# Larger dense-tile edge moved to row dots (32 to 42 tokens, three parts), re-paced dot schedule, and late low halves shared between GpSimd and VectorE

A Trainium2 kernel in raw Bass, reviewed for correctness before it was run.

## The reference

~~~python
import jax, jax.numpy as jnp
from jax import lax
import numpy as np
D_MODEL = 1024
BATCH = 1
SEQ = 512
DEPTH = 1
MIX_WIDTH = D_MODEL
CONV_WIDTH = MIX_WIDTH // 2
CONV_GROUPS = 8
CONV_K = 3
HGRN_WIDTH = MIX_WIDTH - CONV_WIDTH
HGRN_HEAD_DIM = 128
HGRN_HEADS = HGRN_WIDTH // HGRN_HEAD_DIM
CHUNK = 64
IN_COLS = 3 * CONV_WIDTH + 4 * HGRN_WIDTH
N_MEM = 256
MEM_HEADS = 4
MEM_HEAD_DIM = D_MODEL // MEM_HEADS
PEER_HEADS = 8
PEER_N_KEYS = 128
PEER_N_EXPERTS = PEER_N_KEYS * PEER_N_KEYS
PEER_DK = 128
PEER_TOPK = 16
PEER_BLOCK = 128
EPS = 1e-6
kernel_name = "hymba_conv_hgrn2_memxattn_peer"
def rmsnorm(x, w):
    xf = x.astype(jnp.float32)
    y = xf * lax.rsqrt(jnp.mean(xf * xf, axis=-1, keepdims=True) + EPS)
    return (y * w.astype(jnp.float32)).astype(x.dtype)
def short_conv_mixer(b_gate, c_gate, v, conv_w):
    T = v.shape[1]
    u = c_gate * v
    up = jnp.pad(u, ((0, 0), (CONV_K - 1, 0), (0, 0)))
    y = up[:, 0:T] * conv_w[0]
    for j in range(1, CONV_K):
        y = y + up[:, j:j + T] * conv_w[j]
    return b_gate * y
def hgrn2_mixer(q, f, i, g, lb, norm_w):
    B, T, _ = q.shape
    H, Dh, C = HGRN_HEADS, HGRN_HEAD_DIM, CHUNK
    N = T // C
    f32 = jnp.float32
    qa = jax.nn.silu(q.astype(f32))
    fg = lb.astype(f32) + (1.0 - lb.astype(f32)) * jax.nn.sigmoid(f.astype(f32))
    k = 1.0 - fg
    logf = jnp.log(fg)
    def heads(a):
        return a.reshape(B, N, C, H, Dh).transpose(0, 3, 1, 2, 4)
    qh, kh, lh, vh = heads(qa), heads(k), heads(logf), heads(i.astype(f32))
    G = jnp.cumsum(lh, axis=3)
    G_last = G[:, :, :, -1:]
    q_dec = qh * jnp.exp(G)
    k_inv = kh * jnp.exp(-G)
    k_to_end = kh * jnp.exp(G_last - G)
    causal = jnp.tril(jnp.ones((C, C), dtype=bool))
    A = jnp.where(causal, jnp.einsum('bhnck,bhnsk->bhncs', q_dec, k_inv), 0.0)
    o_intra = jnp.einsum('bhncs,bhnsv->bhncv', A, vh)
    U = jnp.einsum('bhnck,bhncv->bhnkv', k_to_end, vh)
    decay = jnp.exp(G_last[:, :, :, 0])
    def step(S, xs):
        d_n, U_n = xs
        return d_n[..., None] * S + U_n, S
    S0 = jnp.zeros((B, H, Dh, Dh), f32)
    _, S_start = lax.scan(step, S0, (jnp.moveaxis(decay, 2, 0), jnp.moveaxis(U, 2, 0)))
    S_start = jnp.moveaxis(S_start, 0, 2)
    o = o_intra + jnp.einsum('bhnck,bhnkv->bhncv', q_dec, S_start)
    o = o.transpose(0, 2, 3, 1, 4).reshape(B, T, H, Dh)
    o = o * lax.rsqrt(jnp.mean(o * o, axis=-1, keepdims=True) + EPS)
    o = o.reshape(B, T, H * Dh) * norm_w.astype(f32) * jax.nn.silu(g.astype(f32))
    return o.astype(q.dtype)
def memory_cross_attention(h, mem_n, wq, wkv, wo):
    B, T, _ = h.shape
    M = mem_n.shape[1]
    q = (h @ wq).reshape(B, T, MEM_HEADS, MEM_HEAD_DIM)
    kv = mem_n @ wkv
    k = kv[..., :D_MODEL].reshape(B, M, MEM_HEADS, MEM_HEAD_DIM)
    v = kv[..., D_MODEL:].reshape(B, M, MEM_HEADS, MEM_HEAD_DIM)
    s = jnp.einsum('bthd,bmhd->bhtm', q, k).astype(jnp.float32) * (MEM_HEAD_DIM ** -0.5)
    p = jax.nn.softmax(s, axis=-1).astype(v.dtype)
    o = jnp.einsum('bhtm,bmhd->bthd', p, v).reshape(B, T, D_MODEL)
    return o @ wo
def peer_ffn(h, w_query, sub_keys, expert_down, expert_up):
    B, T, D = h.shape
    Ntok = B * T
    K = PEER_TOPK
    tokens = h.reshape(Ntok, D)
    q = (tokens @ w_query).reshape(Ntok, PEER_HEADS, 2, PEER_DK)
    s = jnp.einsum('nhpd,hpkd->nhpk', q, sub_keys).astype(jnp.float32)
    s_top, i_top = lax.top_k(s, K)
    cand = (s_top[:, :, 0, :, None] + s_top[:, :, 1, None, :]).reshape(Ntok, PEER_HEADS, K * K)
    cand_idx = (i_top[:, :, 0, :, None] * PEER_N_KEYS + i_top[:, :, 1, None, :]).reshape(Ntok, PEER_HEADS, K * K)
    best, pos = lax.top_k(cand, K)
    expert_idx = jnp.take_along_axis(cand_idx, pos, axis=-1)
    gate = jax.nn.softmax(best, axis=-1)
    nb = Ntok // PEER_BLOCK
    def block(args):
        xb, idx, gb = args
        u = jnp.take(expert_down, idx, axis=0)
        a = jax.nn.gelu(jnp.einsum('nd,nhkd->nhk', xb, u).astype(jnp.float32), approximate=False)
        w = (gb * a).astype(xb.dtype)
        v = jnp.take(expert_up, idx, axis=0)
        return jnp.einsum('nhk,nhkd->nd', w, v)
    out = lax.map(block, (tokens.reshape(nb, PEER_BLOCK, D),
                          expert_idx.reshape(nb, PEER_BLOCK, PEER_HEADS, K),
                          gate.reshape(nb, PEER_BLOCK, PEER_HEADS, K)))
    return out.reshape(B, T, D)
def setup_inputs(seed: int = 0) -> dict:
    key = jax.random.key(seed)
    ks = jax.random.split(key, 24)
    f32 = jnp.float32
    L, D = DEPTH, D_MODEL
    def nrm(k, shape, scale):
        return jax.random.normal(k, shape, f32) * scale
    def gain(k, shape):
        return 1.0 + 0.02 * jax.random.normal(k, shape, f32)
    return {
        "x": jax.random.normal(ks[0], (BATCH, SEQ, D), f32),
        "mem": jax.random.normal(ks[1], (BATCH, N_MEM, D), f32),
        "mix_norm_w": gain(ks[2], (L, D)),
        "w_in": nrm(ks[3], (L, D, IN_COLS), D ** -0.5),
        "conv_w": nrm(ks[4], (L, CONV_K, CONV_WIDTH), CONV_K ** -0.5),
        "conv_norm_w": gain(ks[5], (L, CONV_WIDTH)),
        "hgrn_lb_logits": 0.1 * jax.random.normal(ks[6], (L + 1, HGRN_WIDTH), f32),
        "hgrn_norm_w": gain(ks[7], (L, HGRN_WIDTH)),
        "w_out": nrm(ks[8], (L, MIX_WIDTH, D), MIX_WIDTH ** -0.5),
        "xattn_norm_w": gain(ks[9], (L, D)),
        "mem_norm_w": gain(ks[10], (L, D)),
        "wq_mem": nrm(ks[11], (L, D, D), D ** -0.5),
        "wkv_mem": nrm(ks[12], (L, D, 2 * D), D ** -0.5),
        "wo_mem": nrm(ks[13], (L, D, D), D ** -0.5),
        "ffn_norm_w": gain(ks[14], (L, D)),
        "peer_w_query": nrm(ks[15], (L, D, PEER_HEADS * 2 * PEER_DK), D ** -0.5),
        "peer_sub_keys": nrm(ks[16], (L, PEER_HEADS, 2, PEER_N_KEYS, PEER_DK), PEER_DK ** -0.5),
        "peer_down": nrm(ks[17], (L, PEER_N_EXPERTS, D), D ** -0.5),
        "peer_up": nrm(ks[18], (L, PEER_N_EXPERTS, D), 0.5),
        "final_norm_w": gain(ks[19], (D,)),
    }
def reference(x, mem, mix_norm_w, w_in, conv_w, conv_norm_w, hgrn_lb_logits, hgrn_norm_w, w_out,
              xattn_norm_w, mem_norm_w, wq_mem, wkv_mem, wo_mem, ffn_norm_w,
              peer_w_query, peer_sub_keys, peer_down, peer_up, final_norm_w):
    lb_all = jnp.cumsum(jax.nn.softmax(hgrn_lb_logits.astype(jnp.float32), axis=0), axis=0)
    cw, hw = CONV_WIDTH, HGRN_WIDTH
    for l in range(DEPTH):
        h = rmsnorm(x, mix_norm_w[l])
        proj = h @ w_in[l]
        b_gate = proj[..., 0:cw]
        c_gate = proj[..., cw:2 * cw]
        v_conv = proj[..., 2 * cw:3 * cw]
        o0 = 3 * cw
        q_h = proj[..., o0:o0 + hw]
        f_h = proj[..., o0 + hw:o0 + 2 * hw]
        i_h = proj[..., o0 + 2 * hw:o0 + 3 * hw]
        g_h = proj[..., o0 + 3 * hw:o0 + 4 * hw]
        y_conv = rmsnorm(short_conv_mixer(b_gate, c_gate, v_conv, conv_w[l]), conv_norm_w[l])
        y_hgrn = hgrn2_mixer(q_h, f_h, i_h, g_h, lb_all[l], hgrn_norm_w[l])
        x = x + jnp.concatenate([y_conv, y_hgrn], axis=-1) @ w_out[l]
        h = rmsnorm(x, xattn_norm_w[l])
        mem_n = rmsnorm(mem, mem_norm_w[l])
        x = x + memory_cross_attention(h, mem_n, wq_mem[l], wkv_mem[l], wo_mem[l])
        h = rmsnorm(x, ffn_norm_w[l])
        x = x + peer_ffn(h, peer_w_query[l], peer_sub_keys[l], peer_down[l], peer_up[l])
    return rmsnorm(x, final_norm_w)
_drawn_inputs = setup_inputs
def setup_inputs(seed=0):
    import zlib
    import numpy as np
    out = dict(_drawn_inputs(seed))
    spreads = {}
    factors = {'hgrn_lb_logits': 4.178,
     'hgrn_norm_w': 3.102,
     'xattn_norm_w': 6.272,
     'mem_norm_w': 5.1,
     'final_norm_w': 8.062,
     'ffn_norm_w': 7.712}
    for name, (base, spread) in spreads.items():
        noise = np.random.default_rng([zlib.crc32(name.encode()), seed]).standard_normal(out[name].shape)
        drawn = base * np.exp(spread * noise) if base else spread * noise
        out[name] = __import__('jax').numpy.asarray(drawn.astype(out[name].dtype))
    for name, factor in factors.items():
        out[name] = (out[name] * factor).astype(out[name].dtype)
    return out
~~~

## The kernel before

This version passed the check below.

Parts that the change does not touch are left out, as marked.

~~~python
from contextlib import ExitStack
import concourse.bass as bass
from concourse import mybir
F32 = mybir.dt.float32
F32R = mybir.dt.float32r
BF16 = mybir.dt.bfloat16
U32 = mybir.dt.uint32
ALU = mybir.AluOpType
ACT = mybir.ActivationFunctionType
AX_X = mybir.AxisListType.X
P = 128
D = 1024
KC = D // P
SEQ = 512
NT = SEQ // P
NM = 256
MT = NM // P
CW = 512
CC = CW // P
HH = 4
CH = 64
NCH = SEQ // CH
MH = 4
DH = D // MH
PH = 8
NK = 128
TK = 16
NEG = -3.0e38
EPS = 1e-6
RING = 4
FRONT = 84
RAW0, RAW = 68, 8
QPOS = RAW0 + RAW
USED = FRONT + RAW
ST = NT - 1
DT = NT - 1
DN = DT * P
TILES_LAST = (ST, 0, 1, 2)
CHOSEN = (DT - 1,) + tuple(range(DT - 1))
EXP_AT = (16, 32, 52)
TURN_AT = (20, 40, 60)
AHEAD = TURN_AT[-1]
TB = 8
STEPS = DN // TB
HOTS = 3
PER_GROUP = 6
GROUPS = STEPS // PER_GROUP
DURING = AHEAD + PER_GROUP * GROUPS
DCH = DN // CH
FAR = DCH - 1
GT = 4
PIECES = 8
PIECES_AT = (1, 1, 1, 1, 1, 1, 2, 0)
SLOTS = PH * TK
RING_A, RING_B, RING_C = 7, 4, 8
RING_U = 8
EDGE = 32
PARTS = P // EDGE
EDGE_SLOTS = SLOTS // PARTS
DE = DN - EDGE
E0, E_BASE = P - EDGE, P - 32
ROWS = SLOTS + EDGE_SLOTS
FIRST_EDGE = 44
GEL_AT, SPLIT_AT, LAST_TURN = 12, 20, 28
DOTS_SCORES = (3, 3, 3, 3)
DOTS_CAND = (1, 1, 1, 1)
DOTS_HOT = 6
DOTS_A = DT * (sum(DOTS_SCORES) + sum(DOTS_CAND) + DOTS_HOT)
DOTS_STEP = (0, 0) + (2,) * 10 + (1, 2, 2) * 12
DOTS_END = (1,) * 14
ROWS1, COLS2 = 3, 4
CANDS = ROWS1 * TK + (TK - ROWS1) * COLS2
UPPER = 0xFFFF0000
FIRST_GATHER = 0
KEEP = 16
SPILL = NK - KEEP
def row_stream():
    stream, own, edge = [], 0, 0
    for k in range(ROWS):
# ... lines 80 to 86 left out
STREAM = row_stream()
EDGE_DONE = FIRST_EDGE + EDGE_SLOTS
V_MIX, V_CONV, V_HGRN, V_LB0, V_LB1, V_ATT, V_MEM, V_FFN, V_CW = 0, 8, 12, 16, 20, 24, 32, 40, 48
NV = V_CW + 3 * CC
def build(nc, x_in, mem_in, vecs_in, final_in, ffn_in, front_w, keys_in, down_in, down_rows, up_in, out, gate_dram, hid_dram):
    ctx = ExitStack()
    with ctx:
        def sem(name):
            return ctx.enter_context(nc.semaphore(name))
        KB = 256
        with ExitStack() as over:
            def aliased(name, kb, shape, now):
                if kb > now:
                    over.enter_context(nc.sbuf_tensor(f"pad{kb}", [P, (kb - now) * KB], F32))
                return over.enter_context(nc.sbuf_tensor(name, [P] + shape, F32R))
# ... lines 102 to 120 left out
        kept = ctx.enter_context(nc.sbuf_tensor("kept", [P, 44 * KB], F32))
        under_w = ctx.enter_context(nc.sbuf_tensor("under_w", [P, 16 * KB], F32))
        arena = ctx.enter_context(nc.sbuf_tensor("arena", [P, int(147.5 * KB)], F32))
        psum = ctx.enter_context(nc.psum_tensor("psum", [P, 8, 512], F32))
# ... lines 125 to 154 left out
        KT = at(172, KC * NM, KC, NM)
        Vm = at(180, MT * D, MT, D)
        kk = at(92, HH * SEQ, HH, SEQ)
        G = at(100, HH * SEQ, HH, SEQ)
# ... lines 159 to 161 left out
        S = at(92, HH * NCH * P, HH, NCH, P)
# ... lines 163 to 170 left out
        class TopK:
            def __init__(self, lists, small, rows):
                self.cand = at(lists, PH * CANDS, PH, CANDS)
                self.onehot = at(lists + 8, PH * TK * TK // 2).bitcast(BF16).rearrange("p (m a r) -> p m a r", a=TK, r=2)
# ... lines 175 to 181 left out
                self.posf = at(small + 2, PH * TK).bitcast(BF16).rearrange("p (q m r) -> p q m r", q=2, r=2)
                self.ebest = at(small + 5.5, PH * TK, PH, TK)
                self.hk = at(small + 6, rows * P, rows, P)
        dense_k, sparse_k = TopK(108, 124, 5), TopK(184, 92, 2)
        hk = dense_k.hk
        esum = at(27.75, 16)
        hkT = at(132.5, 5 * DN // 2).bitcast(BF16).rearrange("p (a n r) -> p a n r", a=5, r=2)
        hid = [at(138, DE), at(204, DE)]
        hk_last, split_last = at(136.25, 2 * P, 2, P), at(26, 3 * P, 3, P)
        edge_idx, edge_dot, edge_gel = (at(137.25 + 0.125 * j, EDGE_SLOTS) for j in range(3))
        idx_last, edge_back = at(17, SLOTS), at(18, SLOTS)
        edge_h, own_h = (at(kb, KC * SEQ, KC, SEQ)[:, :, DN:SEQ] for kb in (60, 76))
        idx3, gate3, dot3, gel3, w3 = (at(23.5 + 0.5 * j, SLOTS) for j in range(5))
        ffn_row = at(180, D)
        rows_a = [at(184 + 4 * j if j < 5 else 152 + 4 * j, D) for j in range(RING_A)]
        rows_b = [at(116 + 4 * j, D) for j in range(RING_B)]
        rows_c = [at(kb, D) for kb in (28, 32, 36, 40, 68, 72, 156, 160)]
        h_row = psum[:, 6:8, :].rearrange("p a b -> p (a b)")
        h_chunks = psum[:, 6:8, :].rearrange("p a (k n) -> p (a k) n", k=KC // 2)
# ... lines 201 to 206 left out
        PAIRS = TB // 2
# ... lines 208 to 214 left out
        uraw = at(76, RING_U * D, RING_U, D)
        wraw = at(108, 4 * DN, 4, DN)
        gates = [at(kb, FAR * GT * CH, FAR, GT * CH) for kb in (116, 45, 50, 55)]
        hidr = at(60, 4 * DN, 4, DN)
        ld_mem, ld_vec, ld_fin, ld_last = (sem(n) for n in ("ld_mem", "ld_vec", "ld_fin", "ld_keys_and_ffn"))
        ld_x = [sem(f"ld_x{t}") for t in range(NT)]
        wt = [sem(f"weight_slot{s}") for s in range(RING)]
        block_used = sem("block_used")
        high_ready = sem("high_ready")
        low_ready = sem("low_ready")
        idx_ready = sem("idx_ready")
        ld_a = [sem(f"ld_down_rows_a{j}") for j in range(RING_A)]
        ld_b = [sem(f"ld_down_rows_b{j}") for j in range(RING_B)]
        ld_c = [sem(f"ld_up_rows{j}") for j in range(RING_C)]
        dot_done, gel3_ready, sparse_added = sem("dot_done"), sem("gel3_ready"), sem("sparse_added")
        up_high, up_low = sem("up_high"), sem("up_low")
        consts = sem("consts")
        class Norm:
            def __init__(self, name, src, dst, hT, tiles, gain, col, banks):
# ... lines 234 to 241 left out
        QB = (6, 7, 0, 1)
        SB = (0, 1, 2, 0)
        KEY_ORDER = (2, 3, 0, 1)
        PB = (0, 2, 4, 5, 0, 2, 4, 5, 0, 2, 0, 2)
# ... lines 246 to 256 left out
        MIXED, MIX_PRODUCTS = 2 * NT, NT + 1
# ... lines 258 to 261 left out
        KS = 4
# ... lines 263 to 277 left out
        class Steps:
            def __init__(self, eng, own):
                self.eng, self.own, self.n = eng, own, 0
            def put(self, ins):
                ins.then_inc(self.own, 1)
                self.n += 1
            def end(self):
                self.eng.wait_ge(self.own, self.n)
            def __call__(self, ins):
                self.put(ins)
                self.end()
        block = ctx.enter_context(nc.Block())
        def up_slot(u):
            return (u + RING_U // 2) % RING_U
        def kv_part(n):
            if n < 4:
                return [a[:, 2 * n:2 * n + 2, :] for a in (KT_half[0], KT, KT_half[1])]
            t, hf = (n - 4) % 2, (n - 4) // 2
            return [a[:, t, hf * 512:(hf + 1) * 512] for a in (Vm_half[0], Vm, Vm_half[1])]
        @block.sync
        def _(sp):
            def load_block(b, s):
                sp.dma_start(ring[:, s, :], front_w[bass.ds(b, 1)].rearrange("b p n -> (b p) n")).then_inc(wt[s], 16)
            def load_down(i, s):
                sp.dma_start(ring[:, s, :], down_in[bass.ds(i, 1)].rearrange("b p n -> (b p) n")).then_inc(wt[s], 16)
            for t in range(NT):
                sp.dma_start(x[:, t, :], x_in[t * P:(t + 1) * P, :]).then_inc(ld_x[t], 16)
# ... lines 305 to 320 left out
            def load_up(i, s):
                sp.dma_start(uraw[:, up_slot(s), :], up_in[bass.ds(i, 1)].rearrange("b p n -> (b p) n")).then_inc(ld_up[s], 16)
            def load_gates(i, s):
                sp.dma_start(gates[s], gate_dram[:, :, bass.ds(i * CH, GT * CH)]).then_inc(ld_gate[s], 16)
            def load_hid(i, s):
                sp.dma_start(hidr[:, s, 0:DE], hid_dram[bass.ds(i, 1)].rearrange("b p n -> (b p) n")).then_inc(ld_hid[s], 16)
            def block_of(u):
                return u + SPILL if u < KEEP else u - KEEP
            for g in range(4):
# ... lines 330 to 338 left out
                if g == 3:
                    for s in range(2):
                        sp.wait_ge(stored[s], 16 * PIECES * ((FAR + 1 - s) // 2))
                    sp.wait_ge(dot_done, ROWS)
                    load_gates(block_of(0), 0)
            sp.wait_ge(block_used, USED + NK)
# ... lines 345 to 382 left out
        def _(pool):
            step = Steps(pool, pool_step)
            nc.gpsimd.memset(eps, EPS).then_inc(consts, 1)
            nc.gpsimd.memset(ones, 1.0 / P).then_inc(consts, 1)
            step(nc.gpsimd.memset(ident, 0.0))
            nc.gpsimd.affine_select(out=ident, in_=ident, compare_op=ALU.not_equal, fill=1.0, base=0,
# ... lines 389 to 396 left out
            step(nc.gpsimd.memset(reset, 1.0))
            nc.gpsimd.memset(reset.rearrange("p (c t) -> p c t", t=CH)[:, :, 0:1], 0.0).then_inc(consts, 1)
            def low(b, s):
                pool.wait_ge(high_ready, b + 1)
                nc.gpsimd.tensor_tensor(w_low[:, s, :], ring[:, s, :], w_hi[:, s, :].bitcast(F32),
                                        ALU.subtract).then_inc(low_ready, 1)
            nc.gpsimd.memset(aT, 0.0).then_inc(consts, 1)
            def kv_low_part(n):
                pool.wait_ge(kv_high, n + 1)
                high, raw, lo = kv_part(n)
                nc.gpsimd.tensor_tensor(lo, raw, high.bitcast(F32), ALU.subtract).then_inc(kv_low, 1)
            with pool.Fori(0, 10) as r:
                for s in range(4):
# ... lines 410 to 419 left out
            def down_row(k):
                if k < DOTS_A:
                    slot, landed, ring, ahead = k % RING_A, ld_a, rows_a, RING_A
                else:
                    slot, landed, ring, ahead = (k - DOTS_A) % RING_B, ld_b, rows_b, RING_B
                if k - ahead >= (0 if k < DOTS_A else DOTS_A):
                    pool.wait_ge(dot_done, k - ahead + 1)
                edge, j = STREAM[k]
                if edge and j == 0:
                    pool.wait_ge(edge_moved, 2 * 16 * PARTS)
                nc.gpsimd.indirect_dma_start(ring[slot], None, down_rows, bass.IndirectOffsetOnAxis(
                    (edge_idx if edge else idx3)[:, j:j + 1].bitcast(U32), 0))\
                    .then_inc(landed[slot], 16)
            k = 0
            for i in range(AHEAD + 2):
                low(FRONT + i, i % 4)
                if i == FIRST_GATHER:
                    pool.wait_ge(idx_ready, 1)
                    while k < 5:
                        down_row(k)
                        k += 1
                if i == FIRST_GATHER + 1:
                    while k < RING_A:
                        if k == 5:
                            pool.wait_ge(pk_done, KS + 4 * DT)
                        down_row(k)
                        k += 1
                while k < DOTS_A and i > FIRST_GATHER and (k - RING_A) * (AHEAD - 8 - FIRST_GATHER) < (i - FIRST_GATHER - 1) * (DOTS_A - RING_A):
                    down_row(k)
                    k += 1
            pool.wait_ge(hk_ready, DT - 1)
            pool.wait_ge(hk_tr, DT - 1)
            while k < DOTS_A + RING_B:
                down_row(k)
                k += 1
            for i in range(AHEAD + 2, NK):
                low(FRONT + i, i % 4)
                for _ in range(DOTS_STEP[i - AHEAD] if i < DURING else DOTS_END[i - DURING] if i - DURING < len(DOTS_END) else ROWS):
                    if k < ROWS:
                        down_row(k)
                        k += 1
            assert k == ROWS
            up_rows = up_in.rearrange("b p n -> (b p) n")
            for k in range(SLOTS):
                if k < RING:
                    pool.wait_ge(block_used, USED + NK - RING + k + 1)
# ... lines 466 to 477 left out
        def _(act):
# ... lines 479 to 486 left out
            def root(u, t, n):
                step.end()
                cols = slice(u.col + t, u.col + t + n)
                step(nc.scalar.activation(ms[:, cols], ss[:, cols], ACT.Ln, scale=1.0 / D, bias=eps))
                nc.scalar.activation(rs[:, cols], ms[:, cols], ACT.Exp, scale=-0.5).then_inc(u.root, 1)
            def norm_tiles(u, landed, count):
                for t in range(u.tiles):
# ... lines 494 to 502 left out
            def high(b, s, landed):
                act.wait_ge(wt[s], landed)
                nc.scalar.activation(w_hi[:, s, :], ring[:, s, :], ACT.Copy).then_inc(high_ready, 1)
            def high_up(i, s, landed):
                act.wait_ge(ld_up[s], landed)
# ... lines 508 to 645 left out
            def attention_out(h):
                for c in range(2):
                    act.wait_ge(ao_done, 2 * h + c + 1)
                    nc.scalar.activation(hT_half[0][:, 2 * h + c, :], psum[:, 6 + c, :], ACT.Copy).then_inc(ao_high, 1)
            attention_exp(0)
            attention_exp(1)
# ... lines 652 to 675 left out
            act.wait_ge(ffns.ready, KC)
            nc.scalar.activation(hT_half[0][:, :, DN:SEQ], hT_s, ACT.Copy).then_inc(ffns.high, 1)
            def sparse_query_out(g):
                act.wait_ge(block_used, RAW0 + 4 * g + 4)
# ... lines 680 to 716 left out
            def early(i, s, landed, used, slot_free, done, first=False):
# ... lines 718 to 721 left out
                if slot_free is not None:
                    act.wait_ge(hid_stored[s % 2], slot_free)
                nc.scalar.activation(hid[s % 2], psum[:, 4 + s % 2, 0:DE], ACT.Gelu).then_inc(gelu_out, 1)
                act.wait_ge(gelu_out, done)
                act.dma_start(hid_dram[bass.ds(i, 1)].rearrange("b p n -> (b p) n"), hid[s % 2])\
                    .then_inc(hid_stored[s % 2], 16)
            def early_at(i):
                early(i, i % 4, 16 * ((USED + i + 2) // 4 + 1), USED + i + 1, 16 * (i // 2) if i > 1 else None, i + 3, i == 0)
            def early_tiles(i0, i1):
                with act.Fori(i0 // 4, i1 // 4) as r:
                    for s in range(4):
                        early(r * 4 + s, s, r * 16 + 16 * ((USED + s + 2) // 4 + 1), r * 4 + (USED + s + 1),
                              r * 32 + 16 * (s // 2), r * 4 + (s + 3))
            for i in range(4):
                early_at(i)
            for q in range(PARTS):
                early_at(4 + q)
                act.dma_start(edge_h[q * EDGE:(q + 1) * EDGE], hn[E0:P, DT - 1, :].rearrange("p (k n) -> p k n", k=KC))\
                    .then_inc(edge_moved, 16)
            def turned_out(t):
                here = slice(t * P // 2, (t + 1) * P // 2)
                nc.scalar.activation(hkT[:, 0:4, here, :], psum[:, 0, :].rearrange("p (a n r) -> p a n r", a=4, r=2), ACT.Copy)\
                    .then_inc(hkT_out, 1)
                nc.scalar.activation(hkT[:, 4, here, :], psum[:, 2, 0:P].rearrange("p (n r) -> p n r", r=2), ACT.Copy)\
                    .then_inc(hkT_out, 1)
            for n in range(DT):
                early_tiles((4 + PARTS, TURN_AT[0], TURN_AT[1])[n], EXP_AT[n])
                act.wait_ge(best_ready, n + 2)
                nc.scalar.activation(dense_k.ebest, dense_k.ebest, ACT.Exp).then_inc(e_ready, 1)
                if n == 0:
                    early_at(EXP_AT[0])
                    for q in range(PARTS):
                        if q < 3:
                            early_at(EXP_AT[0] + 1 + q)
                        if q == 0:
                            act.wait_ge(idx_ready, 2)
                        act.dma_start(edge_idx[q * EDGE:(q + 1) * EDGE, :],
                                      idx_last[E0:P, q * EDGE_SLOTS:(q + 1) * EDGE_SLOTS]).then_inc(edge_moved, 16)
                elif n == 1:
                    early_tiles(EXP_AT[n], TURN_AT[n])
                    act.wait_ge(hk_tr, 1)
                    turned_out(CHOSEN[1])
            for i in range(EXP_AT[-1], AHEAD - 1):
                early_at(i)
            act.wait_ge(hk_tr, 2)
            turned_out(CHOSEN[2])
            early_at(AHEAD - 1)
            def store_gates(c, q):
                rows = P // PIECES
                act.dma_start(gate_dram[:, c, q * rows * CH:(q + 1) * rows * CH],
                              stage[:, c % 2, q * rows:(q + 1) * rows, :].rearrange("p i n -> p (i n)"))\
                    .then_inc(stored[c % 2], 16)
            for n in range(STEPS):
                c, k = n // (CH // TB), n % (CH // TB)
                if n != LAST_TURN + 1:
                    early_at(AHEAD + n)
                if n == GEL_AT:
                    act.wait_ge(dot_done, EDGE_DONE)
                    step(nc.scalar.activation(edge_gel, edge_dot, ACT.Gelu))
                if GEL_AT <= n < GEL_AT + PARTS:
                    q = n - GEL_AT
                    act.dma_start(edge_back[E0:P, q * EDGE_SLOTS:(q + 1) * EDGE_SLOTS],
                                  edge_gel[q * EDGE:(q + 1) * EDGE, :]).then_inc(edge_moved, 16)
                if n == LAST_TURN:
                    act.wait_ge(hk_tr, DT)
                    turned_out(CHOSEN[0])
                    early_at(AHEAD + n + 1)
                if k == 0 and c >= 2:
                    act.wait_ge(stored[c % 2], 16 * PIECES * (c // 2))
                for m in (2 * n, 2 * n + 1):
                    act.wait_ge(gate_done, m + 1)
                    nc.scalar.activation(
# ... lines 794 to 802 left out
            for j in range(KEEP):
# ... lines 804 to 811 left out
                act.wait_ge(block_used, USED + i + 1)
                nc.scalar.activation(hid_kept[j][:, 0:DE], psum[:, 4 + i % 2, 0:DE], ACT.Gelu).then_inc(gelu_out, 1)
                if i == NK - 4:
                    act.wait_ge(dot_done, ROWS)
                    high_up(0, 0, 16)
                    weight_high(0, 0)
                if i == NK - 3:
                    act.wait_ge(dot_done, ROWS)
                    nc.scalar.activation(gel3, dot3, ACT.Gelu).then_inc(gel3_ready, 1)
                if i == NK - 2:
                    high_up(1, 1, 16)
# ... lines 823 to 836 left out
            for n, t in enumerate(TILES_LAST):
                if t == ST:
                    act.wait_ge(sparse_added, SLOTS)
                elif n < NT - 1:
                    act.wait_ge(x_added, 2 * t + 2)
# ... lines 842 to 854 left out
        def _(dve):
# ... lines 856 to 957 left out
            for c in range(CC + 1):
# ... lines 959 to 961 left out
                if c:
                    dve.wait_ge(conv_y, CC + c)
                    dve.wait_ge(y_high, c)
                    nc.vector.tensor_tensor(hT_half[1][:, c - 1, :], pB[:, c - 1, :], hT_half[0][:, c - 1, :].bitcast(F32),
                                            ALU.subtract).then_inc(y_ready, 1)
            def residual(done, hf, t, n):
                dve.wait_ge(product_done, done + (2 + n if hf else 1))
                nc.vector.tensor_tensor(x[:, t, hf * 512:(hf + 1) * 512], x[:, t, hf * 512:(hf + 1) * 512],
                                        psum[:, 4 * hf + t, :], ALU.add).then_inc(x_added_to, 1)
            for hf in range(2):
                for t in range(NT):
# ... lines 973 to 989 left out
            def attended(h):
                for c in range(2):
                    dve.wait_ge(ao_high, 2 * h + c + 1)
                    nc.vector.tensor_tensor(hT_half[1][:, 2 * h + c, :], psum[:, 6 + c, :],
                                            hT_half[0][:, 2 * h + c, :].bitcast(F32), ALU.subtract).then_inc(ao_out, 1)
            def attention_q_low(b):
                dve.wait_ge(qp_high, b + 1)
                nc.vector.tensor_tensor(qT_half[1][:, b, :], psum[:, QB[b % 4], :], qT_half[0][:, b, :].bitcast(F32),
                                        ALU.subtract).then_inc(q_out, 1)
            def attention_p_low(h):
                for m in range(MT):
                    dve.wait_ge(qp_high, KC + MT * h + m + 1)
                    nc.vector.tensor_tensor(pT_half[1][:, h % 2, m, :], psum[:, 4 + m, :], pT_half[0][:, h % 2, m, :].bitcast(F32),
                                            ALU.subtract).then_inc(pT_out, 1)
            for b in range(KC):
                attention_q_low(b)
# ... lines 1006 to 1030 left out
            def dots(first, count):
                for k in range(first, first + count):
                    if k < DOTS_A:
                        slot, landed, ring, n = k % RING_A, ld_a, rows_a, k // RING_A
                    else:
                        slot, landed, ring, n = (k - DOTS_A) % RING_B, ld_b, rows_b, (k - DOTS_A) // RING_B
                    dve.wait_ge(landed[slot], 16 * (n + 1))
                    edge, j = STREAM[k]
                    if k == FIRST_EDGE:
                        dve.wait_ge(dot_done, k)
                        dve.wait_ge(edge_moved, 16 * PARTS)
                        step(nc.vector.tensor_tensor(h_chunks, edge_h, ffn_row.rearrange("p (k n) -> p k n", k=KC), ALU.mult))
                    elif k == EDGE_DONE:
                        dve.wait_ge(dot_done, k)
                        step(nc.vector.tensor_copy(h_chunks, own_h))
                    nc.vector.tensor_tensor_reduce(ring[slot], ring[slot], h_row, 1.0, 0.0, ALU.mult, ALU.add,
                                                   (edge_dot if edge else dot3)[:, j:j + 1]).then_inc(dot_done, 1)
                return first + count
            def top16(lists, k, between):
                for values, vals, index in lists:
                    step.put(nc.vector.max(vals[:, 0:8], values))
                k = dots(k, between[0])
                step.end()
                for values, vals, index in lists:
                    step.put(nc.vector.max_index(index[:, 0:8], vals[:, 0:8], values))
                    step.put(nc.vector.match_replace(values, vals[:, 0:8], values, NEG))
# ... lines 1057 to 1130 left out
            nc.vector.scalar_tensor_tensor(idx3.bitcast(U32), sparse_k.hk[:, 0, :], float(NK), sparse_k.hk[:, 1, :],
                                           ALU.mult, ALU.add).then_inc(idx_ready, 1)
            step(gates_of(sparse_k, gate3, 1))
            dve.wait_ge(ld_last, 32)
            dve.wait_ge(qp_out, 16)
            step(nc.vector.tensor_tensor(h_row, hn[:, ST, :], ffn_row, ALU.mult))
            step(nc.vector.tensor_copy(own_h, h_chunks))
            dve.wait_ge(pk_out, KS + 4 * DT)
            kd = 0
            def gate_pieces(gate, where, rest):
                step(nc.vector.tensor_scalar(where[:, 0, :].bitcast(U32), gate.bitcast(U32), UPPER, None, ALU.bitwise_and))
                step(nc.vector.tensor_tensor(rest, gate, where[:, 0, :], ALU.subtract))
                step(nc.vector.tensor_scalar(where[:, 1, :].bitcast(U32), rest.bitcast(U32), UPPER, None, ALU.bitwise_and))
                nc.vector.tensor_tensor(where[:, 2, :], rest, where[:, 1, :], ALU.subtract).then_inc(hk_ready, 1)
            for n, t in enumerate(CHOSEN):
                kd = choose(score[:, t, :], dense_k, kd, DOTS_SCORES, DOTS_CAND, DOTS_HOT, hk if n else hk_last, max(n - 1, 0))
                if n:
                    step(gates_of(dense_k, gate_f, n + 2))
                    gate_pieces(gate_f, hk[:, 2:5, :], gate_r)
                else:
                    nc.vector.scalar_tensor_tensor(idx_last.bitcast(U32), hk_last[:, 0, :], float(NK), hk_last[:, 1, :],
                                                   ALU.mult, ALU.add).then_inc(idx_ready, 1)
                    step.put(nc.vector.memset(edge_back[E_BASE:P, :], 1.0))
                    step(gates_of(dense_k, split_last[:, 2, :], n + 2))
            assert kd == DOTS_A
            def hots(n, s):
                def index(q):
                    return hkT[:, q, n * PAIRS:(n + 1) * PAIRS, :].rearrange("p n (j r) -> p n j r", j=1).to_broadcast([P, PAIRS, P, 2])
                if n:
                    dve.wait_ge(hot_ready, 2 * n)
                if n % (P // TB) == 0:
                    t = n // (P // TB)
                    step.put(nc.vector.tensor_copy(
                        gate_ps.rearrange("p (m q) -> p q m", q=3),
# ... lines 1165 to 1175 left out
            for n in range(STEPS):
                if n == 0:
                    dve.wait_ge(hkT_out, 2 * (DT - 1))
                if n == DN // TB - P // TB:
                    dve.wait_ge(hkT_out, 2 * DT)
                if n == SPLIT_AT:
                    dve.wait_ge(edge_moved, 3 * 16 * PARTS)
                    step(nc.vector.tensor_tensor(split_last[E_BASE:P, 2, :], split_last[E_BASE:P, 2, :], edge_back[E_BASE:P, :],
                                                 ALU.mult))
                    gate_pieces(split_last[:, 2, :], split_last, idx_last)
                if n >= HOTS:
                    dve.wait_ge(gate_done, 2 * (n + 1 - HOTS))
                hots(n, n % HOTS)
                kd = dots(kd, DOTS_STEP[n])
            kd = dots(kd, ROWS - kd)
            dve.wait_ge(gate_done, 2 * STEPS)
            dve.wait_ge(stored[0], 16 * PIECES * ((FAR + 1) // 2))
            for ones_of in hid_ones:
                nc.vector.memset(ones_of[:, :, DE:DN], 1.0).then_inc(edge_ones, 1)
            def low_up(i, s):
                dve.wait_ge(up_high, i + 1)
                nc.vector.tensor_tensor(up_lo[:, up_slot(s), :], uraw[:, up_slot(s), :], up_hi[:, s % 4, :].bitcast(F32),
                                        ALU.subtract).then_inc(up_low, 1)
            def sparse_up(k, s, landed, added):
                dve.wait_ge(ld_c[s], landed)
                if added is not None:
                    dve.wait_ge(sparse_added, added)
                nc.vector.scalar_tensor_tensor(x[:, ST, :], rows_c[s], w3[:, bass.ds(k, 1)], x[:, ST, :],
                                               ALU.mult, ALU.add).then_inc(sparse_added, 1)
            def weigh(i, s, quad, gate_landed, landed, block, kept_hid=None):
                dve.wait_ge(ld_gate[quad], gate_landed)
# ... lines 1207 to 1215 left out
                nc.vector.tensor_tensor(
                    wraw[:, s % 4, FAR * CH:].rearrange("p (i n) -> p i n", i=1),
                    h[:, FAR * CH:].rearrange("p (i n) -> p i n", i=1),
                    stage[:, FAR % 2, bass.ds(block, 1), :], ALU.mult).then_inc(w_raw, 1)
            def weight_low(i, s):
                dve.wait_ge(w_high, i + 1)
                nc.vector.tensor_tensor(wgt_half[1][:, s, :], wraw[:, s, :], wgt_half[0][:, s, :].bitcast(F32),
                                        ALU.subtract).then_inc(w_ready, 1)
            dve.wait_ge(gate_out, 2 * STEPS + 3)
            dve.wait_ge(edge_ones, len(hid_ones))
            weigh(0, 0, 0, 16, SPILL + 3, SPILL, hid_kept[0])
            for s in range(15):
# ... lines 1228 to 1247 left out
            def accumulate(o):
                dve.wait_ge(out_done, o + 1)
                xs = x[:, o // 2, (o % 2) * 512:(o % 2 + 1) * 512]
                nc.vector.tensor_tensor(xs, xs, psum[:, o, :], ALU.add).then_inc(x_added, 1)
            def final(n, t, halves=(slice(0, D),)):
                dve.wait_ge(fin_root, n + 1)
                for c in halves:
# ... lines 1255 to 1271 left out
        def _(pe):
# ... lines 1273 to 1280 left out
            def turn_tiles(u):
                for t in range(u.tiles):
# ... lines 1283 to 1285 left out
                    for k in range(4):
                        ins = nc.tensor.transpose(psum[:, u.banks[k], t * P:(t + 1) * P], u.dst[:, t, k * P:(k + 1) * P], ident)
                        if t == u.tiles - 1:
                            ins.then_inc(u.tr, 1)
                pe.wait_ge(u.h, u.tiles + 2 if u is attn else u.tiles)
            def turn(u):
                turn_tiles(u)
                for k in range(4, KC):
                    pe.wait_ge(u.ready, k - 3)
                    turn_chunk(u, k)
            def three(out, lhs, rhs, first, last):
                nc.tensor.matmul(out, lhs[0], rhs[0], start=first, stop=False)
                nc.tensor.matmul(out, lhs[0], rhs[1], start=False, stop=False)
                return nc.tensor.matmul(out, lhs[1], rhs[0], start=False, stop=last)
            def columns(b, s, rhs, n, bank):
                pe.wait_ge(low_ready, b + 1)
                for k in range(KC):
                    ins = three(psum[:, bank, 0:n], [w[:, s % 4, k * P:(k + 1) * P] for w in w_half],
                                [r[:, k, 0:n] for r in rhs], k == 0, k == KC - 1)
                ins.then_inc(block_used, 1)
            def turned_columns(u, b, bank):
                turn_tiles(u)
                if u is mixn:
                    keep_warm(1)
                pe.wait_ge(low_ready, b + 1)
                for k in range(KC):
                    pe.wait_ge(u.ready, k + 1)
# ... lines 1313 to 1316 left out
                    if k + 4 < KC:
                        turn_chunk(u, k + 4)
            def rows(b, lhs, banks, k0, tile_done=None, order=None):
                pe.wait_ge(low_ready, b + 1)
                steps = [(j, n) for j in range(2) for n in range(len(banks))]
                if tile_done is not None:
# ... lines 1323 to 1347 left out
            def keys(block, b):
# ... lines 1349 to 1352 left out
                columns(block, block % 4, memT_half, NM, b % 2)
            def values(b0, bank):
                for s in range(4):
                    rows(b0 + s, memT_half, range(bank, bank + MT), 2 * s)
# ... lines 1357 to 1545 left out
            for c in range(4 * DT):
                g, t = KEY_ORDER[c // DT], c % DT
                pe.wait_ge(qp_out, max(c // DT * 4 + 4, {4: 13, 5: 14}.get(PB[c], 0)))
                if c >= 4:
                    pe.wait_ge(pk_out, KS + (c - 1 if c >= 10 else c - 3))
                for hp in range(4 * g, 4 * g + 4):
                    ins = nc.tensor.matmul(psum[:, PB[c], hp % 4 * NK:(hp % 4 + 1) * NK], qpT[:, hp, t * P:(t + 1) * P],
                                           keysT[:, hp, :], start=True, stop=True)
                ins.then_inc(pk_done, 1)
            def first_product(i, s):
                pe.wait_ge(gelu_out, i + 1)
                columns(i + FRONT, s, hT_half, DE, 4 + s % 2)
            def gate_step(n, h):
                pe.wait_ge(hot_ready, n * 2 + 2)
                for m in range(2):
                    pe.wait_ge(gate_out, n * 2 + (m + 1))
                    for t in range(4 * m, 4 * m + 4):
                        for q in range(3):
                            ins = nc.tensor.matmul(psum[:, (2 * h + m) % 3, t % 4 * P:(t % 4 + 1) * P],
                                                   hot_j[:, h % HOTS, t // 2, :, t % 2], hot_g[:, h % HOTS, t // 2, q, :, t % 2],
                                                   start=(q == 0), stop=(q == 2))
# ... lines 1567 to 1598 left out
            first_product(AHEAD - 1, 3)
            pe.wait_ge(hkT_out, 2 * (DT - 1))
            with pe.Fori(0, LAST_TURN // 12) as r:
                for h in range(12):
                    first_product(r * 12 + (AHEAD + h), h % 4)
                    gate_step(r * 12 + h, h)
            for n in range(LAST_TURN // 12 * 12, STEPS):
                if n != LAST_TURN + 1:
                    first_product(AHEAD + n, n % 4)
                if n == LAST_TURN:
                    pe.wait_ge(gate_out, 2 * n + 3)
                    turn_indices(DT, hk_last, split_last)
                    first_product(AHEAD + n + 1, (n + 1) % 4)
                    pe.wait_ge(hkT_out, 2 * DT)
                gate_step(n, n % 12)
            with pe.Fori(DURING // 4, NK // 4) as r:
                for s in range(4):
                    first_product(r * 4 + s, s)
            pe.wait_ge(gate_out, 2 * STEPS + 3)
            second_product(0, 0, first=True)
            for s in range(1, RING_U):
                second_product(s, s)
            with pe.Fori(1, NK // RING_U - 1) as r:
                for s in range(RING_U):
                    second_product(r * RING_U + s, s)
            for s in range(RING_U - 2):
                second_product(NK - RING_U + s, s)
# ... lines 1626 to 1631 left out
def kernel(**inputs):
    import numpy as np
    import concourse.bacc as bacc
    from concourse.bass_utils import run_bass_kernel_spmd
    def cols(w):
        return w.reshape(KC, P, -1, P).transpose(2, 1, 0, 3).reshape(-1, P, D)
    def rws(w):
# ... lines 1639 to 1663 left out
    args = [nc.dram_tensor(k, v.shape, mybir.dt.from_np(v.dtype), kind="ExternalInput").ap() for k, v in arrays.items()]
    args.append(nc.dram_tensor("out", (SEQ, D), F32, kind="ExternalOutput").ap())
    args.append(nc.dram_tensor("gate_dram", (P, FAR, NK * CH), F32, kind="Internal").ap())
    args.append(nc.dram_tensor("hid_dram", (NK, P, DE), F32, kind="Internal").ap())
# ... lines 1668 to 1671 left out
~~~

## The change

The change takes 42 tokens instead of 32 out of the dense first product and computes them by gathered expert rows. It packs them as three 42-partition parts with 43, 43 and 42 slots, so the dense product narrows from 352 to 342 columns. The extra row dots are spread over a lull after the top-k work and over the last blocks. To relieve GpSimd at the end, VectorE computes five of the last weight-low halves and signals them on a semaphore of its own.

~~~diff
--- before.py
+++ after.py
@@ -53,22 +53,23 @@
 PIECES_AT = (1, 1, 1, 1, 1, 1, 2, 0)
 SLOTS = PH * TK
 RING_A, RING_B, RING_C = 7, 4, 8
 RING_U = 8
-EDGE = 32
+EDGE = 42
 PARTS = P // EDGE
-EDGE_SLOTS = SLOTS // PARTS
+EDGE_SLOTS = -(-SLOTS // PARTS)
 DE = DN - EDGE
-E0, E_BASE = P - EDGE, P - 32
+E0, E_BASE = P - EDGE, P - 64
 ROWS = SLOTS + EDGE_SLOTS
 FIRST_EDGE = 44
-GEL_AT, SPLIT_AT, LAST_TURN = 12, 20, 28
+GEL_AT, SPLIT_AT, LAST_TURN = 16, 23, 28
 DOTS_SCORES = (3, 3, 3, 3)
 DOTS_CAND = (1, 1, 1, 1)
 DOTS_HOT = 6
-DOTS_A = DT * (sum(DOTS_SCORES) + sum(DOTS_CAND) + DOTS_HOT)
-DOTS_STEP = (0, 0) + (2,) * 10 + (1, 2, 2) * 12
-DOTS_END = (1,) * 14
+DOTS_LULL = 4
+DOTS_A = DT * (sum(DOTS_SCORES) + sum(DOTS_CAND) + DOTS_HOT) + DOTS_LULL
+DOTS_STEP = (0, 0, 1) + (2, 2, 1) * 15
+DOTS_END = (2, 2) * 6 + (1,)
 ROWS1, COLS2 = 3, 4
 CANDS = ROWS1 * TK + (TK - ROWS1) * COLS2
 UPPER = 0xFFFF0000
 FIRST_GATHER = 0
@@ -187,9 +188,9 @@
         esum = at(27.75, 16)
         hkT = at(132.5, 5 * DN // 2).bitcast(BF16).rearrange("p (a n r) -> p a n r", a=5, r=2)
         hid = [at(138, DE), at(204, DE)]
         hk_last, split_last = at(136.25, 2 * P, 2, P), at(26, 3 * P, 3, P)
-        edge_idx, edge_dot, edge_gel = (at(137.25 + 0.125 * j, EDGE_SLOTS) for j in range(3))
+        edge_idx, edge_dot, edge_gel = (at(137.25 + 0.25 * j, EDGE_SLOTS) for j in range(3))
         idx_last, edge_back = at(17, SLOTS), at(18, SLOTS)
         edge_h, own_h = (at(kb, KC * SEQ, KC, SEQ)[:, :, DN:SEQ] for kb in (60, 76))
         idx3, gate3, dot3, gel3, w3 = (at(23.5 + 0.5 * j, SLOTS) for j in range(5))
         ffn_row = at(180, D)
@@ -220,9 +221,9 @@
         ld_x = [sem(f"ld_x{t}") for t in range(NT)]
         wt = [sem(f"weight_slot{s}") for s in range(RING)]
         block_used = sem("block_used")
         high_ready = sem("high_ready")
-        low_ready = sem("low_ready")
+        low_ready, end_low_ready = sem("low_ready"), sem("end_low_ready")
         idx_ready = sem("idx_ready")
         ld_a = [sem(f"ld_down_rows_a{j}") for j in range(RING_A)]
         ld_b = [sem(f"ld_down_rows_b{j}") for j in range(RING_B)]
         ld_c = [sem(f"ld_up_rows{j}") for j in range(RING_C)]
@@ -285,8 +286,16 @@
                 self.eng.wait_ge(self.own, self.n)
             def __call__(self, ins):
                 self.put(ins)
                 self.end()
+        def dve_low(i):
+            return DURING <= i < DURING + 10 and i % 2 == 1
+        def part_slots(q):
+            return slice(q * EDGE_SLOTS, min((q + 1) * EDGE_SLOTS, SLOTS))
+        def part_count(q):
+            return min(EDGE_SLOTS, SLOTS - q * EDGE_SLOTS)
+        def edge_rows(j):
+            return EDGE * sum(j < part_count(q) for q in range(PARTS))
         block = ctx.enter_context(nc.Block())
         def up_slot(u):
             return (u + RING_U // 2) % RING_U
         def kv_part(n):
@@ -426,10 +435,11 @@
                     pool.wait_ge(dot_done, k - ahead + 1)
                 edge, j = STREAM[k]
                 if edge and j == 0:
                     pool.wait_ge(edge_moved, 2 * 16 * PARTS)
-                nc.gpsimd.indirect_dma_start(ring[slot], None, down_rows, bass.IndirectOffsetOnAxis(
-                    (edge_idx if edge else idx3)[:, j:j + 1].bitcast(U32), 0))\
+                rows = edge_rows(j) if edge else P
+                nc.gpsimd.indirect_dma_start(ring[slot][0:rows], None, down_rows, bass.IndirectOffsetOnAxis(
+                    (edge_idx if edge else idx3)[0:rows, j:j + 1].bitcast(U32), 0))\
                     .then_inc(landed[slot], 16)
             k = 0
             for i in range(AHEAD + 2):
                 low(FRONT + i, i % 4)
@@ -452,9 +462,10 @@
             while k < DOTS_A + RING_B:
                 down_row(k)
                 k += 1
             for i in range(AHEAD + 2, NK):
-                low(FRONT + i, i % 4)
+                if not dve_low(i):
+                    low(FRONT + i, i % 4)
                 for _ in range(DOTS_STEP[i - AHEAD] if i < DURING else DOTS_END[i - DURING] if i - DURING < len(DOTS_END) else ROWS):
                     if k < ROWS:
                         down_row(k)
                         k += 1
@@ -733,31 +744,32 @@
                         early(r * 4 + s, s, r * 16 + 16 * ((USED + s + 2) // 4 + 1), r * 4 + (USED + s + 1),
                               r * 32 + 16 * (s // 2), r * 4 + (s + 3))
             for i in range(4):
                 early_at(i)
-            for q in range(PARTS):
+            for q in range(4):
                 early_at(4 + q)
-                act.dma_start(edge_h[q * EDGE:(q + 1) * EDGE], hn[E0:P, DT - 1, :].rearrange("p (k n) -> p k n", k=KC))\
-                    .then_inc(edge_moved, 16)
+                if q < PARTS:
+                    act.dma_start(edge_h[q * EDGE:(q + 1) * EDGE], hn[E0:P, DT - 1, :].rearrange("p (k n) -> p k n", k=KC))\
+                        .then_inc(edge_moved, 16)
             def turned_out(t):
                 here = slice(t * P // 2, (t + 1) * P // 2)
                 nc.scalar.activation(hkT[:, 0:4, here, :], psum[:, 0, :].rearrange("p (a n r) -> p a n r", a=4, r=2), ACT.Copy)\
                     .then_inc(hkT_out, 1)
                 nc.scalar.activation(hkT[:, 4, here, :], psum[:, 2, 0:P].rearrange("p (n r) -> p n r", r=2), ACT.Copy)\
                     .then_inc(hkT_out, 1)
             for n in range(DT):
-                early_tiles((4 + PARTS, TURN_AT[0], TURN_AT[1])[n], EXP_AT[n])
+                early_tiles((8, TURN_AT[0], TURN_AT[1])[n], EXP_AT[n])
                 act.wait_ge(best_ready, n + 2)
                 nc.scalar.activation(dense_k.ebest, dense_k.ebest, ACT.Exp).then_inc(e_ready, 1)
                 if n == 0:
                     early_at(EXP_AT[0])
-                    for q in range(PARTS):
-                        if q < 3:
-                            early_at(EXP_AT[0] + 1 + q)
+                    for q in range(3):
+                        early_at(EXP_AT[0] + 1 + q)
                         if q == 0:
                             act.wait_ge(idx_ready, 2)
-                        act.dma_start(edge_idx[q * EDGE:(q + 1) * EDGE, :],
-                                      idx_last[E0:P, q * EDGE_SLOTS:(q + 1) * EDGE_SLOTS]).then_inc(edge_moved, 16)
+                        if q < PARTS:
+                            act.dma_start(edge_idx[q * EDGE:(q + 1) * EDGE, 0:part_count(q)],
+                                          idx_last[E0:P, part_slots(q)]).then_inc(edge_moved, 16)
                 elif n == 1:
                     early_tiles(EXP_AT[n], TURN_AT[n])
                     act.wait_ge(hk_tr, 1)
                     turned_out(CHOSEN[1])
@@ -776,13 +788,16 @@
                 if n != LAST_TURN + 1:
                     early_at(AHEAD + n)
                 if n == GEL_AT:
                     act.wait_ge(dot_done, EDGE_DONE)
-                    step(nc.scalar.activation(edge_gel, edge_dot, ACT.Gelu))
+                    for rows, cols in ((PARTS * EDGE, slice(0, part_count(PARTS - 1))),
+                                       ((PARTS - 1) * EDGE, slice(part_count(PARTS - 1), EDGE_SLOTS))):
+                        step.put(nc.scalar.activation(edge_gel[0:rows, cols], edge_dot[0:rows, cols], ACT.Gelu))
+                    step.end()
                 if GEL_AT <= n < GEL_AT + PARTS:
                     q = n - GEL_AT
-                    act.dma_start(edge_back[E0:P, q * EDGE_SLOTS:(q + 1) * EDGE_SLOTS],
-                                  edge_gel[q * EDGE:(q + 1) * EDGE, :]).then_inc(edge_moved, 16)
+                    act.dma_start(edge_back[E0:P, part_slots(q)],
+                                  edge_gel[q * EDGE:(q + 1) * EDGE, 0:part_count(q)]).then_inc(edge_moved, 16)
                 if n == LAST_TURN:
                     act.wait_ge(hk_tr, DT)
                     turned_out(CHOSEN[0])
                     early_at(AHEAD + n + 1)
@@ -1042,10 +1057,11 @@
                         step(nc.vector.tensor_tensor(h_chunks, edge_h, ffn_row.rearrange("p (k n) -> p k n", k=KC), ALU.mult))
                     elif k == EDGE_DONE:
                         dve.wait_ge(dot_done, k)
                         step(nc.vector.tensor_copy(h_chunks, own_h))
-                    nc.vector.tensor_tensor_reduce(ring[slot], ring[slot], h_row, 1.0, 0.0, ALU.mult, ALU.add,
-                                                   (edge_dot if edge else dot3)[:, j:j + 1]).then_inc(dot_done, 1)
+                    rows = edge_rows(j) if edge else P
+                    nc.vector.tensor_tensor_reduce(ring[slot][0:rows], ring[slot][0:rows], h_row[0:rows], 1.0, 0.0, ALU.mult, ALU.add,
+                                                   (edge_dot if edge else dot3)[0:rows, j:j + 1]).then_inc(dot_done, 1)
                 return first + count
             def top16(lists, k, between):
                 for values, vals, index in lists:
                     step.put(nc.vector.max(vals[:, 0:8], values))
@@ -1151,8 +1167,9 @@
                     nc.vector.scalar_tensor_tensor(idx_last.bitcast(U32), hk_last[:, 0, :], float(NK), hk_last[:, 1, :],
                                                    ALU.mult, ALU.add).then_inc(idx_ready, 1)
                     step.put(nc.vector.memset(edge_back[E_BASE:P, :], 1.0))
                     step(gates_of(dense_k, split_last[:, 2, :], n + 2))
+            kd = dots(kd, DOTS_LULL)
             assert kd == DOTS_A
             def hots(n, s):
                 def index(q):
                     return hkT[:, q, n * PAIRS:(n + 1) * PAIRS, :].rearrange("p n (j r) -> p n j r", j=1).to_broadcast([P, PAIRS, P, 2])
@@ -1186,9 +1203,15 @@
                 if n >= HOTS:
                     dve.wait_ge(gate_done, 2 * (n + 1 - HOTS))
                 hots(n, n % HOTS)
                 kd = dots(kd, DOTS_STEP[n])
-            kd = dots(kd, ROWS - kd)
+            for i in range(DURING, DURING + len(DOTS_END)):
+                if dve_low(i):
+                    dve.wait_ge(high_ready, FRONT + i + 1)
+                    nc.vector.tensor_tensor(w_low[:, i % 4, :], ring[:, i % 4, :], w_hi[:, i % 4, :].bitcast(F32),
+                                            ALU.subtract).then_inc(end_low_ready, 1)
+                kd = dots(kd, DOTS_END[i - DURING])
+            assert kd == ROWS
             dve.wait_ge(gate_done, 2 * STEPS)
             dve.wait_ge(stored[0], 16 * PIECES * ((FAR + 1) // 2))
             for ones_of in hid_ones:
                 nc.vector.memset(ones_of[:, :, DE:DN], 1.0).then_inc(edge_ones, 1)
@@ -1296,10 +1319,10 @@
             def three(out, lhs, rhs, first, last):
                 nc.tensor.matmul(out, lhs[0], rhs[0], start=first, stop=False)
                 nc.tensor.matmul(out, lhs[0], rhs[1], start=False, stop=False)
                 return nc.tensor.matmul(out, lhs[1], rhs[0], start=False, stop=last)
-            def columns(b, s, rhs, n, bank):
-                pe.wait_ge(low_ready, b + 1)
+            def columns(b, s, rhs, n, bank, lows=None):
+                pe.wait_ge(low_ready, b + 1 if lows is None else lows)
                 for k in range(KC):
                     ins = three(psum[:, bank, 0:n], [w[:, s % 4, k * P:(k + 1) * P] for w in w_half],
                                 [r[:, k, 0:n] for r in rhs], k == 0, k == KC - 1)
                 ins.then_inc(block_used, 1)
@@ -1551,11 +1574,11 @@
                 for hp in range(4 * g, 4 * g + 4):
                     ins = nc.tensor.matmul(psum[:, PB[c], hp % 4 * NK:(hp % 4 + 1) * NK], qpT[:, hp, t * P:(t + 1) * P],
                                            keysT[:, hp, :], start=True, stop=True)
                 ins.then_inc(pk_done, 1)
-            def first_product(i, s):
+            def first_product(i, s, lows=None):
                 pe.wait_ge(gelu_out, i + 1)
-                columns(i + FRONT, s, hT_half, DE, 4 + s % 2)
+                columns(i + FRONT, s, hT_half, DE, 4 + s % 2, lows)
             def gate_step(n, h):
                 pe.wait_ge(hot_ready, n * 2 + 2)
                 for m in range(2):
                     pe.wait_ge(gate_out, n * 2 + (m + 1))
@@ -1610,11 +1633,12 @@
                     turn_indices(DT, hk_last, split_last)
                     first_product(AHEAD + n + 1, (n + 1) % 4)
                     pe.wait_ge(hkT_out, 2 * DT)
                 gate_step(n, n % 12)
-            with pe.Fori(DURING // 4, NK // 4) as r:
-                for s in range(4):
-                    first_product(r * 4 + s, s)
+            for i in range(DURING, NK):
+                if dve_low(i):
+                    pe.wait_ge(end_low_ready, sum(dve_low(j) for j in range(i + 1)))
+                first_product(i, i % 4, FRONT + sum(not dve_low(j) for j in range(i + 1)))
             pe.wait_ge(gate_out, 2 * STEPS + 3)
             second_product(0, 0, first=True)
             for s in range(1, RING_U):
                 second_product(s, s)
~~~

## The check

The check is the build for the chip, then a run in the instruction-level simulator with its race detector on. The run must end, and the outputs must be finite and agree with the reference within bounds. The ways it can end:

A. it passes
B. a data race: two accesses to the same memory (SBUF, PSUM or DRAM) that nothing orders, a PSUM bank conflict among them
C. a semaphore race: a wait that different increments can meet, or an increment or clear that is not ordered with a wait and can change what the wait sees
D. deadlock or hang: instructions wait on each other for ever, whether the build finds the cycle, the simulator stops, or the run times out
E. NaN or inf turns up in an output or on the way
F. wrong values: finite, but they differ from the reference by more than the check allows
G. a read of memory that was never written or still holds another tile's data, or an access out of bounds
H. the build refuses the kernel: no space, an operand or instruction that the hardware rules do not allow, or a check of the builder such as low-precision accumulation
I. the chip stops the program with an error

## The review, before the run

**Counts.** `PARTS`=3, `EDGE_SLOTS`=43, `DE`=342, `E0`=86, `ROWS`=171, `EDGE_DONE`=87. `DOTS_A`=3·22+4=70. `DOTS_STEP` has 48 entries that sum to 76, and `DOTS_END` has 13 that sum to 25. 70+76+25=171, so both `ROWS` asserts and `assert kd == DOTS_A` hold.

**Ragged parts.** `part_count` is 43, 43, 42. `edge_rows(j)` is 126 for j<42 and 84 for j=42. The gather, the dot and the two Gelu calls use exactly these rows. `edge_idx[84:126, 42]` is never written and never read. `edge_back[E0:P, part_slots(q)]` covers all 128 slots.

**Partitions 126 and 127.** The multiply `tensor_tensor(h_chunks, edge_h, ...)` still reads 128 partitions, while the DMAs fill only 126. The other two appear to hold the earlier `hT_half[...][:, :, DN:SEQ]` values, which are written and finite. Edge dots read only `h_row[0:rows]`, and `own_h` later restores the whole row.

**Addresses.** The three edge tensors take 172 bytes each at 137.25, 137.5 and 137.75 KiB. They end at about 137.92, below `hid` at 138. `E_BASE`=64 gives a legal 64-partition operand. Partitions 64–85 of `edge_back` stay 1.0, so those gates are unchanged.

**`edge_moved`.** There are three groups of three DMAs: 48, 96, 144. The waits `16 * PARTS`, `2 * 16 * PARTS` and `3 * 16 * PARTS` match. The dot at k=44 also waits for a row gathered after 96, so the weaker wait of 48 is covered.

**Step order.** The dot count reaches 87 in VectorE step 12, which needs only gate step 9. ScalarE waits for 87 at its step 16. It returns the parts at steps 16–18, VectorE waits at 23, PE turns at 28, and `hkT` is needed at 32. There is no cycle.

**Pool pacing before `AHEAD`.** Row k waits for `dot_done` k−6, and the steeper slope issues rows earlier.
- Rows 66–69 come at i=50–53 and need 60–63 dots.
- Those lie inside the third `choose`, and the exponential at `EXP_AT` 52 needs only low 51, issued before row 67.
- Row 51 (i=38) needs dot 44, the first of the third `choose`. This is safe if `choose` waits for `hk_tr` only where it writes `hk`; that line is not shown.

**`rows_a` reuse.** The lull dots use `rows_a` until k=69. Row 74 waits for `dot_done` 71 and VectorE consumes it in step 4. ScalarE's later gate staging is therefore ordered behind all of them.

**Low halves.** `dve_low` is true for 109, 111, 113, 115, 117.
- For i=109 PE waits for `low_ready` 84+109 and `end_low_ready` 1. For i=110 it waits for 84+110, which Pool's low 110 reaches.
- Each semaphore has one incrementing engine.
- VectorE waits for `high_ready` FRONT+i+1. As with Pool's own low, this orders the landed ring slot and, through ScalarE's `block_used` wait, PE's last read of the `w_low` slot.
- Overwriting that slot later follows PE's use, which waited for VectorE.

**End-phase deadlock.** Pool at i=109 issues rows 152 and 153, which need 149 and 150 dots; VectorE supplies 150 in its i=109 turn. Row 170 goes out at i=118 and needs 167, supplied in VectorE's i=118 turn. ScalarE's visible waits for `dot_done` ROWS come at i=124 and 125, well after high 118.

**Hardware rules.** The product writes 342 fp32 columns, inside the 512-column bank limit of the Trainium skill's PSUM page. Engine operands with 126 or 84 partitions start at partition 0. The odd starts (86, 42, 84) appear only in DMAs.

**Numerics.** Edge tokens use fp32 dots, the same Gelu and the same three-piece gate split. The ones at `DE:DN` lie within the last chunk (320–383).

**Least trusted.** The hidden SP loads of `ring` deserve the least trust. `low_ready` now ends at 207 instead of 212, so an SP wait on it for more than 207 would never be met. The visible code frees weight slots by `block_used` (`pool.wait_ge(block_used, USED + NK - RING + k + 1)`), which still counts every block.

A 0.80, B 0.05, C 0.02, D 0.06, E 0.01, F 0.02, G 0.02, H 0.02, I 0.00

Forecast: A.

## The result

The version read memory that it had not written, or went out of bounds.

~~~text
RuntimeError: Attempt to read data for sbuf tensor arena (id: 34) accessed memory that's potentially conflicting with
  - hT_high (line 102, 
~~~

## The repair

A later version passed the same check. Against the failing version:

~~~diff
--- before.py
+++ after.py
@@ -1047,20 +1047,22 @@
                 for k in range(first, first + count):
                     if k < DOTS_A:
                         slot, landed, ring, n = k % RING_A, ld_a, rows_a, k // RING_A
                     else:
                         slot, landed, ring, n = (k - DOTS_A) % RING_B, ld_b, rows_b, (k - DOTS_A) // RING_B
                     dve.wait_ge(landed[slot], 16 * (n + 1))
                     edge, j = STREAM[k]
                     if k == FIRST_EDGE:
                         dve.wait_ge(dot_done, k)
-                        dve.wait_ge(edge_moved, 16 * PARTS)
-                        step(nc.vector.tensor_tensor(h_chunks, edge_h, ffn_row.rearrange("p (k n) -> p k n", k=KC), ALU.mult))
+                        dve.wait_ge(edge_moved, 2 * 16 * PARTS)
+                        rows = PARTS * EDGE
+                        step(nc.vector.tensor_tensor(h_chunks[0:rows], edge_h[0:rows],
+                                                     ffn_row[0:rows].rearrange("p (k n) -> p k n", k=KC), ALU.mult))
                     elif k == EDGE_DONE:
                         dve.wait_ge(dot_done, k)
                         step(nc.vector.tensor_copy(h_chunks, own_h))
                     rows = edge_rows(j) if edge else P
                     nc.vector.tensor_tensor_reduce(ring[slot][0:rows], ring[slot][0:rows], h_row[0:rows], 1.0, 0.0, ALU.mult, ALU.add,
                                                    (edge_dot if edge else dot3)[0:rows, j:j + 1]).then_inc(dot_done, 1)
                 return first + count
             def top16(lists, k, between):
                 for values, vals, index in lists:
~~~

## Why

**The fault.** The new size does not fill the partition dimension, and one instruction still reads all of it.

Before the change `EDGE` was 32 and `PARTS` was 4. The DMAs into `edge_h[q * EDGE:(q + 1) * EDGE]` therefore wrote 4·32 = 128 partitions. After it, `EDGE` is 42 and `PARTS` is 128 // 42 = 3. The DMAs write 0–41, 42–83 and 84–125, and none of them writes partitions 126 and 127 of `edge_h`.

At `k == FIRST_EDGE` VectorE runs this line, unchanged by the edit:

`step(nc.vector.tensor_tensor(h_chunks, edge_h, ffn_row.rearrange("p (k n) -> p k n", k=KC), ALU.mult))`

Its operand `edge_h` has no row slice, so it takes 128 partitions, the last two included.

**Why the message names two tensors.** `edge_h` is the `DN:SEQ` slice of a view made by `at(60, KC * SEQ, KC, SEQ)`, and the tool calls the tensor being read `arena`. The other, `hT_high`, is reported at "line 102". The change adds one line above that point, so this is line 101 of the version before, the `return over.enter_context(nc.sbuf_tensor(name, [P] + shape, F32R))` inside `aliased`. `hT_high` is thus a separate tensor laid over the same bytes.

The likely sequence is this:
- ScalarE writes all 128 partitions with `nc.scalar.activation(hT_half[0][:, :, DN:SEQ], hT_s, ACT.Copy)`, taking `hT_half[0]` to be `hT_high`.
- The three DMAs rewrite partitions 0–125 through `arena`.
- VectorE reads 0–127 through `arena`. Partitions 126 and 127 still belong to `hT_high`, and the simulator refuses the read.

The change did narrow the gather, the dot and both Gelu calls to `edge_rows(j)` or an equal count. The multiply that prepares `h_row` was left at full height.

**The repair.** The lines that remove the fault are `rows = PARTS * EDGE` and the slices `h_chunks[0:rows]`, `edge_h[0:rows]` and `ffn_row[0:rows]`. With 126 rows the multiply reads only the rows of `edge_h` that the DMAs wrote. This takes the refused read away rather than hiding it from the check. No result is lost: edge dots read `h_row[0:rows]` with 126 or 84 rows, and at `EDGE_DONE` `nc.vector.tensor_copy(h_chunks, own_h)` rewrites every partition.

The other edit raises the wait from `16 * PARTS` (48) to `2 * 16 * PARTS` (96). It cannot supply partitions 126 and 127, which none of the six DMAs counted by 96 writes. It also appears redundant as an order. VectorE first waits for `landed[slot]` of row 44, and Pool issues the first edge row only after `pool.wait_ge(edge_moved, 2 * 16 * PARTS)`. That holds if row 44 is the first edge row, as `FIRST_EDGE` says; the body of `row_stream` is left out.

**Not settled.** The tool text is cut off and names no instruction. The definitions of `at` and `hT_half` are left out, so the identity of `hT_half[0]` with `hT_high` and the exact overlay are inferred from names, shapes and the message. The two halves of the repair were not run apart.

## On a chip

By the code shown, the extra read would do no harm on a chip: the product in partitions 126 and 127 of `h_row` is read by no edge dot and is overwritten by the copy from `own_h` at `EDGE_DONE`. The Trainium skill's SBUF page takes an operand's partitions from dim 0 alone, and this multiply is elementwise, so the stale rows cannot reach the others. In the evidence shown only the checker objects; no run on a chip is shown.

## The review in hindsight

The review found the exact instruction and the exact two partitions, then dismissed them: "The other two appear to hold the earlier `hT_half[...][:, :, DN:SEQ]` values, which are written and finite." It assumed that written, finite and later discarded bytes are acceptable to read. It did not ask through which tensor they had been written.

The visible code shows two kinds of handle over one space. `arena` is its own `nc.sbuf_tensor`, while `aliased` returns another `nc.sbuf_tensor` in F32R. The paragraph itself placed the stale bytes under `hT_half` and the read under `edge_h`, so the question of ownership was in hand. For a VectorE read such as this one, the simulator does not accept bytes that still belong to an earlier tensor, whatever their values.

The data-flow argument was right as far as the values go: the two rows are never used. Because of it G received 0.02, and the least trust went to the hidden `ring` loads instead. The remark that the wait of 48 is covered by the later 96 is still consistent with the evidence.

## What to carry to other kernels

When a block size stops dividing 128, list every instruction that touches the packed buffer and compare its partition count with the partitions the writers fill, here 3·42 = 126 against 128. Narrow the full-height preparation steps along with the gathers and reductions. In memory shared by several tensor handles, a leftover row counts for the simulator as another tensor's data even when it is finite and its result is thrown away, so showing that the values are dead does not clear the read.
